# A change to a kernel

A Trainium2 kernel in raw Bass. Each change is traced through the code before it is run; then its result is given, and at the end why.

## The inputs

From the reference program:

~~~python
D_MODEL = 1024
BATCH = 1
SEQ = 128
DEPTH = 2
DEC_BATCH = 1
DEC_SEQ = 256
PAST_LEN = 128
GRID_W = 64
N_HEADS = 8
N_KV_HEADS = 2
HEAD_DIM = 64
GQA_GROUP = N_HEADS // N_KV_HEADS
AXIS_ROPE_DIM = HEAD_DIM // 2
ROPE_THETA = 10000.0
Q_BLOCK = 128
ATT_Q = N_HEADS * HEAD_DIM
ATT_KV = N_KV_HEADS * HEAD_DIM
CONV_CH = 512
CONV_K = 31
FOURIER_GROUPS = 4
FOURIER_GROUP_CH = 128
FOURIER_CH = FOURIER_GROUPS * FOURIER_GROUP_CH
SGU_GROUPS = 4
SGU_GROUP_CH = 128
SGU_CH = SGU_GROUPS * SGU_GROUP_CH
CHUNK = 128
FFN_DIM = 2816
N_SUBLAYERS = 3
N_MOD = 3 * N_SUBLAYERS
EVEN_IN = ATT_Q + 2 * ATT_KV + 2 * CONV_CH
EVEN_OUT = ATT_Q + CONV_CH
ODD_IN = FOURIER_CH + 2 * SGU_CH
ODD_OUT = FOURIER_CH + SGU_CH
N_EVEN = (DEPTH + 1) // 2
N_ODD = DEPTH // 2
RMS_EPS = 1e-6
LN_EPS = 1e-5
kernel_name = 'hybrid_diffusion_prefix_trunk_step'
_drawn_inputs = setup_inputs
def setup_inputs(seed: int = 0) -> dict:
    key = jax.random.key(seed)
    ks = jax.random.split(key, 25)
    def nrm(k, shape, s):
        return jax.random.normal(k, shape, jnp.float32) * s
    return {
        'x_prompt': nrm(ks[0], (BATCH, SEQ, D_MODEL), 1.0),
        'x_sample': nrm(ks[1], (DEC_BATCH, DEC_SEQ, D_MODEL), 1.0),
        'cache_k': nrm(ks[2], (DEC_BATCH, N_EVEN, PAST_LEN, N_KV_HEADS, HEAD_DIM), 1.0),
        'cache_v': nrm(ks[3], (DEC_BATCH, N_EVEN, PAST_LEN, N_KV_HEADS, HEAD_DIM), 1.0),
        'c': nrm(ks[4], (DEC_BATCH, D_MODEL), 1.0),
        'c_ctx': nrm(ks[5], (D_MODEL,), 1.0),
        'w_mod': nrm(ks[6], (DEPTH, D_MODEL, N_MOD * D_MODEL), 0.3 * D_MODEL ** -0.5),
        'b_mod': nrm(ks[7], (DEPTH, N_MOD * D_MODEL), 0.01),
        'norm_g': 1.0 + nrm(ks[8], (DEPTH, N_SUBLAYERS, D_MODEL), 0.05),
        'ffn_w_in': nrm(ks[9], (DEPTH, 2, D_MODEL, 2 * FFN_DIM), D_MODEL ** -0.5),
        'ffn_w_out': nrm(ks[10], (DEPTH, 2, FFN_DIM, D_MODEL), FFN_DIM ** -0.5),
        'ev_w_in': nrm(ks[11], (N_EVEN, D_MODEL, EVEN_IN), D_MODEL ** -0.5),
        'ev_w_out': nrm(ks[12], (N_EVEN, EVEN_OUT, D_MODEL), EVEN_OUT ** -0.5),
        'q_norm_g': 1.0 + nrm(ks[13], (N_EVEN, HEAD_DIM), 0.05),
        'k_norm_g': 1.0 + nrm(ks[14], (N_EVEN, HEAD_DIM), 0.05),
        'conv_w': nrm(ks[15], (N_EVEN, CONV_K, CONV_CH), CONV_K ** -0.5),
        'conv_b': nrm(ks[16], (N_EVEN, CONV_CH), 0.01),
        'conv_norm_g': 1.0 + nrm(ks[17], (N_EVEN, CONV_CH), 0.05),
        'conv_norm_b': nrm(ks[18], (N_EVEN, CONV_CH), 0.01),
        'od_w_in': nrm(ks[19], (N_ODD, D_MODEL, ODD_IN), D_MODEL ** -0.5),
        'od_w_out': nrm(ks[20], (N_ODD, ODD_OUT, D_MODEL), ODD_OUT ** -0.5),
        'sgu_norm_g': 1.0 + nrm(ks[21], (N_ODD, SGU_CH), 0.05),
        'sgu_norm_b': nrm(ks[22], (N_ODD, SGU_CH), 0.01),
        'sgu_w': nrm(ks[23], (N_ODD, SGU_GROUPS, CHUNK, CHUNK), CHUNK ** -0.5),
        'sgu_b': 1.0 + nrm(ks[24], (N_ODD, SGU_GROUPS, CHUNK), 0.01),
    }
def setup_inputs(seed=0):
    import zlib
    import numpy as np
    out = dict(_drawn_inputs(seed))
    spreads = {}
    factors = {'cache_k': 8.0,
     'cache_v': 8.0,
     'b_mod': 3.836,
     'q_norm_g': 8.0,
     'conv_b': 8.0,
     'conv_norm_g': 8.0,
     'conv_norm_b': 8.0,
     'sgu_norm_g': 8.0,
     'sgu_norm_b': 8.0,
     'sgu_b': 8.0}
    for name, (base, spread) in spreads.items():
        noise = np.random.default_rng([zlib.crc32(name.encode()), seed]).standard_normal(out[name].shape)
        drawn = base * np.exp(spread * noise) if base else spread * noise
        out[name] = __import__('jax').numpy.asarray(drawn.astype(out[name].dtype))
    for name, factor in factors.items():
        out[name] = (out[name] * factor).astype(out[name].dtype)
    return out
~~~

## The kernel

This version passes the check below. Parts that the changes do not touch are left out, as marked.

~~~python
from contextlib import ExitStack
import numpy as np
import concourse.bass as bass
import concourse.mybir as mybir
FP32 = mybir.dt.float32
F32R = mybir.dt.float32r
ALU = mybir.AluOpType
ACT = mybir.ActivationFunctionType
AX = mybir.AxisListType
P = 128
D_MODEL, CTX, LAT, PAST = 1024, 128, 256, 128
TOK = CTX + LAT
TT = TOK // P
SEGS = [(0, 0, CTX), (1, CTX, TOK)]
KT = D_MODEL // P
FFN = 2816
FT = FFN // P
HEADS, KV_HEADS, HD = 8, 2, 64
QT = HEADS * HD // P
GRID_W, THETA = 64, 10000.0
CONV_CH, CONV_K = 512, 31
CT = CONV_CH // P
PADW = CONV_K // 2
PAD_AT = [PADW, 2 * PADW + CTX]
PAD_N = 3 * PADW + TOK
CONV_N = PAD_N - (CONV_K - 1)
CONV_AT = [0, CTX + PADW]
N_MOD = 9
N_SUB = 6
MODT = N_MOD * KT
RMS_EPS, LN_EPS = 1e-6, 1e-5
EARLY_TAPS = 3
POOL_TILES, TAP_BUFS = [0, 3], 2
DVE_TILES = [1, 2]
RING = 3
MRING = 3
UNIT = 2048
HALF = UNIT // 2
FFN_OUT_UNITS = FT // 2
FFN_UNITS = FT + FFN_OUT_UNITS
M0_UNITS, M1_UNITS = 11, 10
_sizes = [FFN_UNITS, M0_UNITS, FFN_UNITS, FFN_UNITS, M1_UNITS, FFN_UNITS]
UNIT0 = [sum(_sizes[:i]) for i in range(6)]
UNITS = sum(_sizes)
PAIR = 2 * P
PAIR_TILES = 2
GROUPS_FIRST = 3
LOOPS = (FT - 1) // RING
MOD_LOOPS = {0: LOOPS, 2: LOOPS, 3: LOOPS - 1, 5: 0}
MOD_EXTRA = {0: 1, 2: 0, 3: 0, 5: 0}
GROUP0, _p = {}, GROUPS_FIRST
for _s in (0, 2, 3, 5):
    GROUP0[_s] = _p
    _p += MOD_LOOPS[_s] + MOD_EXTRA[_s]
assert _p * MRING == 2 * MODT // PAIR_TILES
LAYER_PAIRS = MODT // PAIR_TILES
FFN_OF = {0: (0, 0), 2: (0, 1), 3: (1, 0), 5: (1, 1)}
COND_ROWS = 32
COND_AT = 2 * (MRING - 1)
A_BMOD, A_NORM_G, A_ROWS = 0, MODT, MODT + N_SUB * KT
B_BMOD, B_CONV_B = 0, MODT
B_CN_G, B_CN_B, B_SN_G, B_SN_B = (B_CONV_B + CT * i for i in range(1, 5))
B_QG = B_CONV_B + 5 * CT
B_KG, B_ROWS = B_QG + 1, B_QG + 2
R_SWAP, R_COS, R_SIN, R_N = 0, P, P + LAT, P + 2 * LAT
F_CH, F_LAT, F_CTX, F_N = 0, 2 * P, 2 * P + 4 * LAT, 2 * P + 4 * LAT + 2 * P
def shape_constants():
    ident = np.eye(P, dtype=np.float32)
    swap = ident.reshape(P // 2, 2, P)[:, ::-1].reshape(P, P)
    t = np.arange(LAT)
    row, col = (t // GRID_W).astype(np.float32), (t % GRID_W).astype(np.float32)
    half = HD // 2
    freq = (1.0 / np.float32(THETA) ** (np.arange(0, half, 2, dtype=np.float32) / np.float32(half))).astype(np.float32)
    ang = np.concatenate([row[:, None] * freq, col[:, None] * freq], axis=-1)
    cos = np.repeat(np.cos(ang), 2, axis=1).T
    sin = np.repeat(np.sin(ang), 2, axis=1).T * np.tile([-1.0, 1.0], half)[:, None]
    rope = np.concatenate([swap, np.tile(cos, (2, 1)), np.tile(sin, (2, 1))], axis=1)
    def dft(n):
        a = 2 * np.pi * (np.outer(np.arange(n), np.arange(n)) % n) / n
        return np.cos(a), np.sin(a)
    cc, cs = dft(P)
    lc, ls = dft(LAT)
    lat = np.concatenate([lc[0:P], -ls[0:P], lc[P:], -ls[P:]], axis=1)
    fourier = np.concatenate([cc, cs, lat, cc, -cs], axis=1)
    return (ident, np.ascontiguousarray(rope, dtype=np.float32), np.ascontiguousarray(fourier, dtype=np.float32))
def weight_units(ffn_w_in, ffn_w_out, ev_w_in, ev_w_out, od_w_in, od_w_out):
    units = np.empty((UNITS, P, 2, HALF), np.float32)
    def column_tiles(u, w, tiles):
        for h, t in enumerate(tiles):
            units[u, :, h] = w[:, t * P:(t + 1) * P].reshape(KT, P, P).transpose(1, 0, 2).reshape(P, HALF)
    def out_block(u, w, kt0, d0):
        for h in range(2):
            block = w[(kt0 + 2 * h) * P:(kt0 + 2 * h + 2) * P, d0 * P:(d0 + 4) * P]
            units[u, :, h] = block.reshape(2, P, 4 * P).transpose(1, 0, 2).reshape(P, HALF)
    for s in (0, 2, 3, 5):
        layer, which = FFN_OF[s]
        for t in range(FT):
            column_tiles(UNIT0[s] + t, ffn_w_in[layer, which], (t, FT + t))
        for t in range(FFN_OUT_UNITS):
            rows = ffn_w_out[layer, which, 2 * t * P:(2 * t + 2) * P]
            units[UNIT0[s] + FT + t] = rows.reshape(2, P, HALF).transpose(1, 0, 2)
    a0 = HEADS * HD // P + 2 * KV_HEADS * HD // P
    tiles = [(a0, a0 + CT), (a0 + 1, a0 + CT + 1), (4, 5), (0, 1), (2, 3), (a0 + 2, a0 + CT + 2), (a0 + 3, a0 + CT + 3)]
    for j, pair in enumerate(tiles):
        column_tiles(UNIT0[1] + j, ev_w_in[0], pair)
    for j, (kt0, d0) in enumerate(((0, 0), (0, 4), (4, 0), (4, 4))):
        out_block(UNIT0[1] + CT + 3 + j, ev_w_out[0], kt0, d0)
    for j, base in enumerate((8, 10, 0, 2, 4, 6)):
        column_tiles(UNIT0[4] + j, od_w_in[0], (base, base + 1))
    for j, (kt0, d0) in enumerate(((0, 4), (0, 0), (4, 0), (4, 4))):
        out_block(UNIT0[4] + 6 + j, od_w_out[0], kt0, d0)
    return units.reshape(UNITS, P, UNIT)
def modulation_pairs(w_mod):
    w = w_mod.reshape(2, KT, P, LAYER_PAIRS, PAIR).transpose(0, 3, 2, 1, 4)
    return np.ascontiguousarray(w, dtype=np.float32).reshape(2 * LAYER_PAIRS, P, UNIT)
def build(nc, x_prompt, x_sample, cache_k, cache_v, c, c_ctx, b_mod, norm_g,
          q_norm_g, k_norm_g, conv_w, conv_b, conv_norm_g, conv_norm_b,
          sgu_norm_g, sgu_norm_b, sgu_w, sgu_b, k_ident, k_rope, k_fourier, w_units, w_pairs,
          y_prompt, y_sample, new_cache_k, new_cache_v):
    ctx = ExitStack()
    with ctx:
        def sb(name, shape, dt=FP32, stack=ctx):
            return stack.enter_context(nc.sbuf_tensor(name, shape, dt))
        def sem(name):
            return ctx.enter_context(nc.semaphore(name))
# ... lines 126 to 128 left out
        m_raw = sb("m_raw", [P, MRING, UNIT])
# ... lines 130 to 141 left out
        mod_cols = sb("mod_cols", [P, 2 * MODT, 2])
# ... lines 143 to 200 left out
        ps = ctx.enter_context(nc.psum_tensor("ps", [P, 8, 512], FP32))
# ... lines 202 to 204 left out
        unit_done = sem("unit_done")
        mod_in = [sem(f"mod_in{i}") for i in range(MRING)]
        mod_used = sem("mod_used")
        part_copied = sem("part_copied")
        cols_done = sem("cols_done")
        cols_copied = sem("cols_copied")
        const_in, cond_in, x_in = sem("const_in"), sem("cond_in"), sem("x_in")
# ... lines 212 to 249 left out
        def slot(u):
            return u % RING
        def probs(m):
            return e_sig if m % 2 else prob
        def conv_sum():
            return rot[:].rearrange("p a b -> p (a b)")[:, 0:CONV_N]
        @block.sync
        def _(sp):
            def load_unit(u, i=0):
                sp.wait_ge(lo_done, u + 1 + RING * i)
                sp.dma_start(w_raw[:, slot(u), :].unsqueeze(1),
                             w_units[bass.ds(u + i * RING, 1)].rearrange("u p n -> p u n")).then_inc(raw_in[slot(u)], 16)
            def load_pair(group, b, i=0):
                sp.wait_ge(mod_used, MRING * group + b + 1 + MRING * i)
                sp.dma_start(m_raw[:, b, :].unsqueeze(1),
                             w_pairs[bass.ds(MRING * group + b + i * MRING, 1)].rearrange("u p n -> p u n")
                             ).then_inc(mod_in[b], 16)
            def load_ffn(s):
                u0, g0 = UNIT0[s], GROUP0[s]
                if s == 0:
                    for pair in range(MRING, MRING * GROUPS_FIRST):
                        if pair == MRING * GROUPS_FIRST - 2:
                            load_unit(u0)
                        load_pair(pair // MRING, pair % MRING)
                else:
                    load_unit(u0)
                load_unit(u0 + 1)
                load_unit(u0 + 2)
                mods = MOD_LOOPS[s]
                rounds = min(mods, LOOPS - 1)
                done = 0
                for n, with_mods in ((rounds, True), (LOOPS - 1 - rounds, False)):
                    if n > 0:
                        with sp.Fori(0, n) as i:
                            for b in range(RING):
                                load_unit(u0 + 3 + RING * done + b, i)
                                if with_mods:
                                    load_pair(g0 + done, b, i)
                        done += n
                for b in range(RING):
                    load_unit(u0 + 3 + RING * done + b)
                    if mods == LOOPS:
                        load_pair(g0 + done, b)
                if MOD_EXTRA[s]:
                    for b in range(MRING):
                        load_pair(g0 + mods, b)
                with sp.Fori(0, (FFN_OUT_UNITS - 2) // RING) as i:
                    for b in range(RING):
                        load_unit(u0 + FT + 2 + b, i)
            sp.dma_start(ident[:], k_ident).then_inc(const_in, 16)
            sp.dma_start(cond_rows[0:KT, :], c_ctx.rearrange("(r n) -> r n", n=P)).then_inc(cond_in, 16)
            sp.dma_start(cond_rows[KT:2 * KT, :], c[0].rearrange("(r n) -> r n", n=P)).then_inc(cond_in, 16)
            for b in range(MRING):
                load_pair(0, b)
            sp.dma_start(x_nat[:, 0, :], x_prompt[0]).then_inc(x_in, 16)
            sp.dma_start(x_nat[:, 1:TT, :], x_sample[0].rearrange("(a p) n -> p a n", p=P)).then_inc(x_in, 16)
            load_ffn(0)
            u = UNIT0[1]
            for n in range(5):
                load_unit(u + n)
            sp.wait_ge(a_ready, 2 * KT)
            sp.wait_ge(unit_done, RING + UNIT0[1])
            for dst, src in ((rope[:], k_rope), (ck_nat[:], cache_k[0, 0].rearrange("t g d -> t (g d)")),
                             (v_nat[:, TT, :], cache_v[0, 0].rearrange("t g d -> t (g d)"))):
                sp.dma_start(dst, src).then_inc(e_in, 16)
            for n in range(5, M0_UNITS):
                load_unit(u + n)
# ... lines 317 to 319 left out
            for j in range(M1_UNITS):
                load_unit(u + j)
                if j == 3:
                    sp.wait_ge(a_ready, 5 * KT)
                    sp.wait_ge(unit_done, RING + u)
                    for dst, src in ((fourier[:], k_fourier), (ws_nat[:], sgu_w[0].rearrange("g p q -> p g q"))):
                        sp.dma_start(dst, src).then_inc(o_in, 16)
                    for g in range(CT):
                        sp.dma_start(bs[:, g, :], sgu_b[0, g:g + 1, :].to_broadcast([P, P])).then_inc(o_in, 16)
            load_ffn(5)
            for tt in range(TT):
                sp.wait_ge(out_c, tt + 1)
                dst = y_prompt[0] if tt == 0 else y_sample[0, (tt - 1) * P:tt * P, :]
                sp.dma_start(dst, x_nat[:, tt, :]).then_inc(out_done, 16)
            sp.wait_ge(out_done, 16 * TT)
            sp.wait_ge(cache_out, 32)
        @block.gpsimd
        def _(pool):
# ... lines 338 to 340 left out
            def add_squares(n):
                for d in range(1, ADDED):
# ... lines 343 to 345 left out
                    first = n_sq[:, 0, :] if d == 1 else n_acc[:]
                    nc.gpsimd.tensor_tensor(n_acc[:], first, n_sq[:, d, :], ALU.add).then_inc(acc_done, 1)
            add_squares(0)
            add_squares(1)
# ... lines 350 to 388 left out
        def _(act):
# ... lines 390 to 408 left out
            def split(u, i=0):
                act.wait_ge(raw_in[slot(u)], 16 * (u // RING + 1) + 16 * i)
                act.wait_ge(unit_done, u + 1 + RING * i)
                nc.scalar.activation(w_hi[:, slot(u), :], w_raw[:, slot(u), :], ACT.Copy).then_inc(hi_done, 1)
            def preload(n, func):
                nc.scalar.activation(warm[:, n:n + 1], ones[:, 0:1], func)
            def norm_stats(n):
                preload(n, ACT.Sqrt)
                for d in range(KT):
                    act.wait_ge(x_ready, KT * n + d + 1)
                    nc.scalar.activation(n_sq[:, d, :], x[:, d, :], ACT.Square).then_inc(sq_done, 1)
                act.wait_ge(ms_done, n + 1)
                nc.scalar.activation(stat[:, 4:4 + TT], stat[:, 0:TT], ACT.Sqrt).then_inc(root_done, 1)
            def norm(n):
                for d in range(KT):
                    for cnd, lo, hi in SEGS:
                        act.wait_ge(full_done, 2 * (KT * n + d) + cnd + 1)
                        nc.scalar.activation(a_hi[:, d, lo:hi], n_full[:, d, lo:hi], ACT.Identity,
                                             bias=m_shift[:, n, d, cnd:cnd + 1]).then_inc(a_hi_done, 1)
            def ffn(s):
                u0, f = UNIT0[s], FFN_AT[s]
                def step(t, b, i):
                    split(u0 + t + 2, i)
                    act.wait_ge(unit_done, RING + u0 + t + 1 + RING * i)
                    act.wait_ge(h_ready, FT * f + t + 1 + RING * i)
                    nc.scalar.activation(glu[:, 0, :], ps[:, 2 * b, 0:TOK], ACT.Silu).then_inc(silu_done, 1)
                    act.wait_ge(prod_done, RING + FT * f + t + 1 + RING * i)
                    nc.scalar.activation(h_hi[:, bass.ds(t + RING * i, 1), :], glu[:],
                                         ACT.Copy).then_inc(h_hi_done, 1)
                step(0, 0, 0)
                with act.Fori(0, LOOPS) as i:
                    for b in range(RING):
                        step(1 + b, (1 + b) % RING, i)
                split(u0 + FT + 2)
                ahead = min(FFN_UNITS - FT - 2, UNITS - (u0 + FT + 3))
                with act.Fori(0, ahead // RING) as i:
                    for b in range(RING):
                        split(u0 + FT + 3 + b, i)
                for b in range(ahead // RING * RING, ahead):
                    split(u0 + FT + 3 + b)
                if s < 5:
                    split(u0 + FFN_UNITS + 1)
# ... lines 451 to 457 left out
            split(0)
            norm(0)
            split(1)
            ffn(0)
            norm_stats(1)
            norm(1)
            u = UNIT0[1]
# ... lines 465 to 469 left out
            def tap_products(m, k0, k1):
                j = POOL_TILES[m]
                for k in range(k0, k1):
# ... lines 473 to 480 left out
                    if n >= TAP_BUFS:
                        act.wait_ge(tap_added, n + 1 - TAP_BUFS)
                    nc.scalar.activation(taps_buf[:, n % TAP_BUFS, :], src, ACT.Copy, scale=w).then_inc(tap_ready, 1)
            split(u + 2)
            sigmoid(0, 0)
# ... lines 486 to 488 left out
            for n in range(2, 5):
# ... lines 490 to 492 left out
                for h in range(2):
# ... lines 494 to 497 left out
                    if tile is not None:
                        act.wait_ge(qk_copied, m + 1)
                        nc.scalar.activation(qk_sq[:, tile, :], dst, ACT.Square).then_inc(qk_sq_done, 1)
            act.wait_ge(e_t, 1)
            nc.scalar.activation(v_nat[:, 0:TT, :], ps[:, 3, 0:TOK].rearrange("p (a b) -> p a b", a=TT),
# ... lines 503 to 521 left out
            def mix_high(j):
                nc.scalar.activation(a_hi[:, j, :], ps[:, j % 2, 0:TOK], ACT.Copy).then_inc(mix_hi, 1)
# ... lines 524 to 632 left out
        def _(dve):
            self_n = [0]
            def mark(ins):
                ins.then_inc(dve_self, 1)
                self_n[0] += 1
                return self_n[0]
            def split(u, i=0):
                dve.wait_ge(hi_done, u + 1 + RING * i)
                nc.vector.tensor_tensor(w_lo[:, slot(u), :], w_raw[:, slot(u), :], w_hi[:, slot(u), :].bitcast(FP32),
                                        ALU.subtract).then_inc(lo_done, 1)
            def part_copy(g, i=0):
                dve.wait_ge(mod_used, MRING * (g + 2) + MRING * i)
                if g:
                    dve.wait_ge(cols_done, g + i)
                nc.vector.tensor_copy(mod_part[:], ps[:, 6, 0:PAIR]).then_inc(part_copied, 1)
            def cols_copy(g, i=0):
                dve.wait_ge(cols_done, g + 1 + i)
                n = MRING * PAIR_TILES
                dst = mod_cols[:, bass.ds(n * g + n * i, n), :].rearrange("p (a q) c -> p q a c", a=MRING)
                nc.vector.tensor_copy(dst, ps[:, 7, 0:2 * n].rearrange("p (q a c) -> p q a c", q=PAIR_TILES, a=MRING)
                                      ).then_inc(cols_copied, 1)
            def groups(tiles):
                return -(-tiles // (MRING * PAIR_TILES))
            def bias(s, which):
                layer, m = s // 3, 3 * (s % 3) + which
                v, base = (vec_a, A_BMOD) if layer == 0 else (vec_b, B_BMOD)
                return v[:, base + m * KT:base + (m + 1) * KT].unsqueeze(2).to_broadcast([P, KT, 2])
            def raw_mod(s, which):
                t = (s // 3) * MODT + (3 * (s % 3) + which) * KT
                return mod_cols[:, t:t + KT, :]
            def modulation_in(s):
                dve.wait_ge(rows_c, 2)
                dve.wait_ge(cols_copied, 1 + groups((3 * s + 2) * KT))
                mark(nc.vector.tensor_tensor(m_shift[:, s], raw_mod(s, 0), bias(s, 0), ALU.add))
                dve.wait_ge(dve_self, mark(nc.vector.tensor_tensor(m_scale[:, s], raw_mod(s, 1), bias(s, 1), ALU.add)))
                g = vec_a[:, A_NORM_G + s * KT:A_NORM_G + (s + 1) * KT].unsqueeze(2).to_broadcast([P, KT, 2])
                dve.wait_ge(dve_self, mark(nc.vector.scalar_tensor_tensor(
                    m_scale[:, s], m_scale[:, s], 1.0, g, ALU.add, ALU.mult)))
            def modulation_gate(s):
                dve.wait_ge(cols_copied, 1 + groups(3 * (s + 1) * KT))
                n = mark(nc.vector.tensor_tensor(m_gate[:, s], raw_mod(s, 2), bias(s, 2), ALU.add))
                dve.wait_ge(dve_self, n)
                if s % 3 != 1:
                    dve.wait_ge(dve_self, mark(nc.vector.tensor_scalar(m_gate[:, s], m_gate[:, s], 0.5, None, ALU.mult)))
            def residual(s, d):
                for cnd, lo, hi in SEGS:
                    ins = nc.vector.scalar_tensor_tensor(x[:, d, lo:hi], ps[:, d, lo:hi], m_gate[:, s, d, cnd:cnd + 1],
                                                         x[:, d, lo:hi], ALU.mult, ALU.add)
                ins.then_inc(x_ready, 1)
            def norm_stats(n, unit=None):
                if unit is not None:
                    split(unit)
                dve.wait_ge(stat_done, n + 1)
                nc.vector.tensor_scalar(stat[:, 0:TT], ps[:, 0, 0:TT], 1.0 / D_MODEL, RMS_EPS,
                                        ALU.mult, ALU.add).then_inc(ms_done, 1)
                dve.wait_ge(root_done, n + 1)
                dve.wait_ge(dve_self, mark(nc.vector.reciprocal(stat[:, 8:8 + TT], stat[:, 4:4 + TT])))
                nc.vector.tensor_tensor(n_diag[:], ident[:].unsqueeze(1).to_broadcast([P, TT, P]),
                                        stat[:, 8:8 + TT].unsqueeze(2).to_broadcast([P, TT, P]), ALU.mult).then_inc(diag_done, 1)
            def norm(n):
                bank = BC_BANK[n]
                dve.wait_ge(bc_done, n + 1)
                for d in range(KT + 1):
                    if d < KT:
                        for cnd, lo, hi in SEGS:
                            nc.vector.scalar_tensor_tensor(n_full[:, d, lo:hi], ps[:, bank, lo:hi],
                                                           m_scale[:, n, d, cnd:cnd + 1], x[:, d, lo:hi],
                                                           ALU.mult, ALU.mult).then_inc(full_done, 1)
                    if d >= 1:
                        e = d - 1
                        for cnd, lo, hi in SEGS:
                            dve.wait_ge(a_hi_done, 2 * (KT * n + e) + cnd + 1)
                            ins = nc.vector.scalar_tensor_tensor(a_lo[:, e, lo:hi], n_full[:, e, lo:hi],
                                                                 m_shift[:, n, e, cnd:cnd + 1],
                                                                 a_hi[:, e, lo:hi].bitcast(FP32), ALU.add, ALU.subtract)
                        ins.then_inc(a_ready, 1)
            def ffn(s):
                u0, f, g0 = UNIT0[s], FFN_AT[s], GROUP0[s]
                def step(t, b, i, group):
                    split(u0 + t + 2, i)
                    if group is not None:
                        part_copy(group, i)
                    dve.wait_ge(silu_done, FT * f + t + 1 + RING * i)
                    nc.vector.tensor_tensor(glu[:, 0, :], glu[:, 0, :], ps[:, 2 * b + 1, 0:TOK],
                                            ALU.mult).then_inc(prod_done, 1)
                    dve.wait_ge(h_hi_done, FT * f + t + 1 + RING * i)
                    nc.vector.tensor_tensor(h_lo[:, bass.ds(t + RING * i, 1), :], glu[:],
                                            h_hi[:, bass.ds(t + RING * i, 1), :].bitcast(FP32),
                                            ALU.subtract).then_inc(h_ready, 1)
                    if group is not None:
                        cols_copy(group, i)
                step(0, 0, 0, None)
                done = 0
                for n, mod in ((MOD_LOOPS[s], True), (LOOPS - MOD_LOOPS[s], False)):
                    if n:
                        with dve.Fori(0, n) as i:
                            for b in range(RING):
                                t = 1 + RING * done + b
                                step(t, (1 + b) % RING, i, g0 if mod and b == RING - 1 else None)
                        done += n
                for g in range(g0 + MOD_LOOPS[s], g0 + MOD_LOOPS[s] + MOD_EXTRA[s]):
                    part_copy(g)
                    cols_copy(g)
                split(u0 + FT + 2)
                ahead = min(FFN_UNITS - FT - 2, UNITS - (u0 + FT + 3))
                with dve.Fori(0, ahead // RING) as i:
                    for b in range(RING):
                        split(u0 + FT + 3 + b, i)
                for b in range(ahead // RING * RING, ahead):
                    split(u0 + FT + 3 + b)
                modulation_gate(s)
                for d in range(KT):
                    if d < KT - 1:
                        dve.wait_ge(y_done, (KT - 1) * f + M_Y[s] + d + 1)
                    else:
                        dve.wait_ge(unit_done, RING + u0 + FFN_UNITS)
                    residual(s, d)
                if s < 5:
                    modulation_in(s + 1)
# ... lines 752 to 810 left out
            NS = 2 * TT * (QT + 1)
# ... lines 812 to 856 left out
            def mix_low(j, src):
                dve.wait_ge(mix_hi, j + 1)
                nc.vector.tensor_tensor(a_lo[:, j, :], src, a_hi[:, j, :].bitcast(FP32), ALU.subtract).then_inc(mix_ready, 1)
# ... lines 860 to 946 left out
            for g in range(CT):
# ... lines 948 to 952 left out
                dve.wait_ge(o_copied, 12)
                nc.vector.tensor_tensor(o_sq[:, g, :], o_sq[:, g, :], o_u[:, g, :], ALU.mult).then_inc(o_bias, 1)
            for g in range(CT):
                dve.wait_ge(mix_hi, 2 * QT + 2 * CT + g + 1)
# ... lines 957 to 972 left out
        def _(pe):
            mm = nc.tensor.matmul
            def three(out, whi, wlo, mhi, mlo, start, stop):
                mm(out, whi, mhi, start=start, stop=False)
                mm(out, whi, mlo, start=False, stop=False)
                return mm(out, wlo, mhi, start=False, stop=stop)
            def tile_of(w, u, n):
                return w[:, slot(u), n * P:(n + 1) * P]
            def in_unit(u, banks, i=0):
                pe.wait_ge(lo_done, RING + u + 1 + RING * i)
                for k in range(KT):
                    for h in range(2):
                        ins = three(ps[:, banks + h, 0:TOK], tile_of(w_hi, u, h * KT + k), tile_of(w_lo, u, h * KT + k),
                                    a_hi[:, k, :], a_lo[:, k, :], k == 0, k == KT - 1)
                ins.then_inc(unit_done, 1)
            def first_units(u, banks, n, together=True, between=None):
                if not together:
                    for k in range(KT):
                        pe.wait_ge(a_ready, KT * n + k + 1)
                        if k == 0:
                            pe.wait_ge(lo_done, RING + u + 1)
                        for h in range(2):
                            ins = three(ps[:, banks[0] + h, 0:TOK], tile_of(w_hi, u, h * KT + k),
                                        tile_of(w_lo, u, h * KT + k), a_hi[:, k, :], a_lo[:, k, :], k == 0, k == KT - 1)
                    ins.then_inc(unit_done, 1)
                    if between is not None:
                        between()
                    in_unit(u + 1, banks[1])
                    return
                for m in range(2):
                    pe.wait_ge(lo_done, RING + u + m + 1)
                for k in range(KT):
                    pe.wait_ge(a_ready, KT * n + k + 1)
                    for m in range(2):
                        for h in range(2):
                            ins = three(ps[:, banks[m] + h, 0:TOK], tile_of(w_hi, u + m, h * KT + k),
                                        tile_of(w_lo, u + m, h * KT + k), a_hi[:, k, :], a_lo[:, k, :], k == 0, k == KT - 1)
                        if k == KT - 1:
                            ins.then_inc(unit_done, 1)
            def mod_sums(g, b, i=0):
                pe.wait_ge(mod_in[b], 16 * (g + 1) + 16 * i)
                for k in range(KT):
                    j = k % 4
                    ins = mm(ps[32 * j:32 * j + 32, 6, 0:PAIR], cond[:, k, COND_AT - 2 * b:COND_AT - 2 * b + COND_ROWS],
                             m_raw[:, b, k * PAIR:(k + 1) * PAIR], start=b == 0 and k < 4, stop=b == MRING - 1 and k >= 4)
                ins.then_inc(mod_used, 1)
            def mod_columns(g, i=0):
                pe.wait_ge(part_copied, g + 2 + i)
                pe.wait_ge(cols_copied, g + 1 + i)
                n = 2 * MRING
                for q in range(PAIR_TILES):
                    ins = mm(ps[:, 7, q * n:(q + 1) * n], mod_part[:, q * P:(q + 1) * P], mod_pick[:], start=True, stop=True)
                ins.then_inc(cols_done, 1)
            def token_sums(out, src, k, last):
                for tt in range(TT):
                    ins = mm(out[:, tt:tt + 1], src[:, tt * P:(tt + 1) * P], ones[:, 0:1], start=(k == 0 and tt == 0),
                             stop=last, skip_group_check=True)
                return ins
            def spread(bank, diag):
                for tt in range(TT):
                    ins = mm(ps[:, bank, tt * P:(tt + 1) * P], ones[:], diag[:, tt, :], start=True, stop=True)
                return ins
            def norm_sums(n):
                for d in range(ADDED, KT):
                    pe.wait_ge(sq_done, KT * n + d + 1)
                    token_sums(ps[:, 0, :], n_sq[:, d, :], d - ADDED, False)
                pe.wait_ge(acc_done, (ADDED - 1) * (n + 1))
                token_sums(ps[:, 0, :], n_acc[:], 1, True).then_inc(stat_done, 1)
            def norm_spread(n):
                pe.wait_ge(diag_done, n + 1)
                spread(BC_BANK[n], n_diag).then_inc(bc_done, 1)
            def norm(n):
                norm_sums(n)
                norm_spread(n)
            def ffn(s):
                u0, f, g0 = UNIT0[s], FFN_AT[s], GROUP0[s]
                mods = MOD_LOOPS[s]
                def step(t, i, pair):
                    if pair is not None:
                        mod_sums(*pair, i)
                    pe.wait_ge(prod_done, FT * f + t + 1 + RING * i)
                    in_unit(u0 + t, 2 * (t % RING), i)
                    if pair is not None and pair[1] == MRING - 1:
                        mod_columns(pair[0], i)
                if s == 0:
                    first_units(u0, (0, 2), s, False, lambda: mod_sums(g0, 0))
                else:
                    if mods:
                        mod_sums(g0, 0)
                    first_units(u0, (0, 2), s)
                rounds = LOOPS - 1 if mods in (0, LOOPS) else mods - 1
                with pe.Fori(0, rounds) as i:
                    step(2, i, (g0, 1) if mods else None)
                    step(3, i, (g0, 2) if mods else None)
                    step(4, i, (g0 + 1, 0) if mods else None)
                for r in range(rounds, LOOPS):
                    step(2 + RING * r, 0, (g0 + r, 1) if r < mods else None)
                    step(3 + RING * r, 0, (g0 + r, 2) if r < mods else None)
                    if r < LOOPS - 1:
                        step(4 + RING * r, 0, (g0 + r + 1, 0) if r + 1 < mods else None)
                for g in range(g0 + MOD_LOOPS[s], g0 + MOD_LOOPS[s] + MOD_EXTRA[s]):
                    for b in range(MRING):
                        mod_sums(g, b)
                    mod_columns(g)
                def out_unit(u, t, i, first=False):
                    pe.wait_ge(lo_done, RING + u + 1 + RING * i)
                    for h in range(2):
                        fm = bass.ds(2 * t + h + 2 * RING * i, 1)
                        mhi, mlo = h_hi[:, fm, :], h_lo[:, fm, :]
                        for d in (2, 3, 4, 5, 6, 7, 0, 1) if first else range(KT):
                            if first and h == 0 and d in (2, 4, 0):
                                pe.wait_ge(prod_done, RING + FT * f + FT - {2: 2, 4: 1, 0: 0}[d])
                            if first and h == 0 and d == 6 and mods:
                                pe.wait_ge(cols_copied, 1 + g0 + mods + MOD_EXTRA[s])
                            ins = three(ps[:, d:d + 1, 0:TOK], tile_of(w_hi, u, h * KT + d), tile_of(w_lo, u, h * KT + d),
                                        mhi, mlo, first and h == 0, False)
                    ins.then_inc(unit_done, 1)
                pe.wait_ge(h_ready, 1 + FT * f + 2)
                out_unit(u0 + FT, 0, 0, True)
                pe.wait_ge(h_ready, 1 + FT * (f + 1))
                with pe.Fori(0, (FFN_OUT_UNITS - 2) // RING) as i:
                    for b in range(RING):
                        out_unit(u0 + FT + 1 + b, 1 + b, i)
                u = u0 + FFN_UNITS - 1
                pe.wait_ge(lo_done, RING + u + 1)
                for d in range(KT):
                    for h in range(2):
                        ft = FT - 2 + h
                        ins = three(ps[:, d, 0:TOK], tile_of(w_hi, u, h * KT + d), tile_of(w_lo, u, h * KT + d),
                                    h_hi[:, ft, :], h_lo[:, ft, :], False, h == 1)
                    ins.then_inc(y_done if d < KT - 1 else unit_done, 1)
            def proj_out(u, kt0, d0, last, ready, beside=None):
                pe.wait_ge(lo_done, RING + u + 1)
                for d in range(4):
# ... lines 1107 to 1248 left out
            def variances(m, sq, bank):
                pe.wait_ge(ln_added, (CT - 1) * (m + 1))
                token_sums(ps[:, bank, :], sq[:, 0, :], 0, True).then_inc(ln_stat, 1)
# ... lines 1252 to 1335 left out
FFN_AT = {0: 0, 2: 1, 3: 2, 5: 3}
M_Y = {0: 0, 2: 6, 3: 6, 5: 12}
O_BANK = [0, 2, 6, 0, 2, 6]
O_ZBANK = [0, 1, 2, 3, 5, 0]
O_VBANK = [7, 1, 2]
GLU_BANK = [0, 6, 4, 6]
QKV_BANK = {2: 2, 3: 4, 4: 0}
BC_BANKS = [0, 1, 2, 3, 7]
SWAP_BANKS = [(0, 2, 2), (2, 4, 0), (4, 5, 1)]
ADDED = KT - 2
SCORE_BANK = [4, 2]
PAIR_STEPS = QT * TT
BC_BANK = [5, 5, 7, 7, 7, 7]
_INS = ["x_prompt", "x_sample", "cache_k", "cache_v", "c", "c_ctx", "b_mod", "norm_g", "q_norm_g", "k_norm_g",
        "conv_w", "conv_b", "conv_norm_g", "conv_norm_b", "sgu_norm_g", "sgu_norm_b", "sgu_w", "sgu_b"]
_PROJECTIONS = ["ffn_w_in", "ffn_w_out", "ev_w_in", "ev_w_out", "od_w_in", "od_w_out"]
_OUTS = [(1, CTX, D_MODEL), (1, LAT, D_MODEL), (1, 1, CTX, KV_HEADS, HD), (1, 1, CTX, KV_HEADS, HD)]
def kernel(**inputs):
# ... lines 1354 to 1357 left out
    named.update(zip(("k_ident", "k_rope", "k_fourier"), shape_constants()))
    named["w_units"] = weight_units(*(np.asarray(inputs[n]) for n in _PROJECTIONS))
    named["w_pairs"] = modulation_pairs(np.asarray(inputs["w_mod"]))
    arrays, args = {}, []
    for name, a in named.items():
        arrays[f"in_{name}"] = a
        args.append(nc.dram_tensor(f"in_{name}", a.shape, mybir.dt.from_np(a.dtype), kind="ExternalInput").ap())
    for i, shape in enumerate(_OUTS):
        args.append(nc.dram_tensor(f"out_{i}", shape, FP32, kind="ExternalOutput").ap())
# ... lines 1367 to 1370 left out
~~~

## The check

Each version is built for the chip and then run in the instruction-level simulator with its race detector on. The run must end, and the outputs must be finite and agree with the reference within bounds. A version can fail by a data race, a semaphore race, a deadlock, NaN or inf, wrong values, a read of memory that it has not written, or a refusal by the build. The simulator fills memory that was never written with NaN and refuses most reads of bytes that still belong to an earlier tile. The race detector takes semaphore waits and drains, with what follows from them, as order. Queue order serves between TensorE's matmuls and transposes, except in the row-tile case below; on another engine it does not order a compute instruction's write after an earlier compute instruction's read, whatever the distance. It also counts as data races, when nothing orders them, two engines on one PSUM bank and 32-partition quadrant, reads included; two matmuls from different row tiles of one tiling mode into one bank and quadrant; and two Pool instructions in which different Q7 cores both read or both write the same 16 partitions, the cores being counted from each operand's start partition. A wait on an engine's compute instruction covers its earlier compute instructions. Most reads of SBUF or PSUM bytes last written under another tensor's name are refused, padding included.

## Change 1, to the kernel above

~~~diff
--- before.py
+++ after.py
@@ -46,13 +46,16 @@
 PAIR_TILES = 2
 GROUPS_FIRST = 3
 LOOPS = (FT - 1) // RING
-MOD_LOOPS = {0: LOOPS, 2: LOOPS, 3: LOOPS - 1, 5: 0}
-MOD_EXTRA = {0: 1, 2: 0, 3: 0, 5: 0}
-GROUP0, _p = {}, GROUPS_FIRST
+FIRST_TILES = MRING * GROUPS_FIRST * PAIR_TILES
+MOD_TILES = 2 * MODT - FIRST_TILES
+TILES_BEFORE = {0: 3, 2: 0, 3: 0, 5: 2}
+TILE_LOOPS = {0: LOOPS, 2: LOOPS, 3: LOOPS, 5: 2}
+TILES_OUT = {0: [3, 3] + [2] * 8, 2: [2] + [1] * 9, 3: [3] + [2] * 8 + [0], 5: [0] * 10}
+TILE0, _t = {}, 0
 for _s in (0, 2, 3, 5):
-    GROUP0[_s] = _p
-    _p += MOD_LOOPS[_s] + MOD_EXTRA[_s]
-assert _p * MRING == 2 * MODT // PAIR_TILES
+    TILE0[_s] = _t
+    _t += TILES_BEFORE[_s] + MRING * TILE_LOOPS[_s] + sum(TILES_OUT[_s])
+assert _t == MOD_TILES and MRING == RING
 LAYER_PAIRS = MODT // PAIR_TILES
 FFN_OF = {0: (0, 0), 2: (0, 1), 3: (1, 0), 5: (1, 1)}
 COND_ROWS = 32
@@ -111,11 +114,15 @@
         out_block(UNIT0[4] + 6 + j, od_w_out[0], kt0, d0)
     return units.reshape(UNITS, P, UNIT)
 def modulation_pairs(w_mod):
-    w = w_mod.reshape(2, KT, P, LAYER_PAIRS, PAIR).transpose(0, 3, 2, 1, 4)
-    return np.ascontiguousarray(w, dtype=np.float32).reshape(2 * LAYER_PAIRS, P, UNIT)
+    n = MRING * GROUPS_FIRST
+    w = w_mod[0, :, 0:n * PAIR].reshape(KT, P, n, PAIR).transpose(2, 1, 0, 3)
+    return np.ascontiguousarray(w, dtype=np.float32).reshape(n, P, UNIT)
+def modulation_rows(w_mod):
+    w = w_mod.transpose(0, 2, 1).reshape(2 * MODT, P, D_MODEL)[FIRST_TILES:]
+    return np.ascontiguousarray(w, dtype=np.float32)
 def build(nc, x_prompt, x_sample, cache_k, cache_v, c, c_ctx, b_mod, norm_g,
           q_norm_g, k_norm_g, conv_w, conv_b, conv_norm_g, conv_norm_b,
-          sgu_norm_g, sgu_norm_b, sgu_w, sgu_b, k_ident, k_rope, k_fourier, w_units, w_pairs,
+          sgu_norm_g, sgu_norm_b, sgu_w, sgu_b, k_ident, k_rope, k_fourier, w_units, w_pairs, w_rows,
           y_prompt, y_sample, new_cache_k, new_cache_v):
     ctx = ExitStack()
     with ctx:
@@ -205,6 +212,9 @@
         unit_done = sem("unit_done")
         mod_in = [sem(f"mod_in{i}") for i in range(MRING)]
         mod_used = sem("mod_used")
+        tile_in = [sem(f"tile_in{i}") for i in range(MRING)]
+        half_used, tile_used = sem("half_used"), sem("tile_used")
+        rows_in, silu_rows = sem("rows_in"), sem("silu_rows")
         part_copied = sem("part_copied")
         cols_done = sem("cols_done")
         cols_copied = sem("cols_copied")
@@ -253,6 +263,12 @@
             return e_sig if m % 2 else prob
         def conv_sum():
             return rot[:].rearrange("p a b -> p (a b)")[:, 0:CONV_N]
+        def mod_rows(b):
+            return m_raw[:, b, 0:D_MODEL]
+        def cond_row(cnd):
+            return m_raw[:, cnd, D_MODEL:UNIT]
+        def row_products():
+            return m_raw[:, 2, D_MODEL:UNIT]
         @block.sync
         def _(sp):
             def load_unit(u, i=0):
@@ -264,8 +280,13 @@
                 sp.dma_start(m_raw[:, b, :].unsqueeze(1),
                              w_pairs[bass.ds(MRING * group + b + i * MRING, 1)].rearrange("u p n -> p u n")
                              ).then_inc(mod_in[b], 16)
+            def load_tile(n, i=0):
+                if n >= MRING:
+                    sp.wait_ge(tile_used, n - MRING + 1 + MRING * i)
+                sp.dma_start(mod_rows(n % MRING).unsqueeze(1),
+                             w_rows[bass.ds(n + MRING * i, 1)].rearrange("t p n -> p t n")).then_inc(tile_in[n % MRING], 16)
             def load_ffn(s):
-                u0, g0 = UNIT0[s], GROUP0[s]
+                u0, n = UNIT0[s], TILE0[s]
                 if s == 0:
                     for pair in range(MRING, MRING * GROUPS_FIRST):
                         if pair == MRING * GROUPS_FIRST - 2:
@@ -275,27 +296,29 @@
                     load_unit(u0)
                 load_unit(u0 + 1)
                 load_unit(u0 + 2)
-                mods = MOD_LOOPS[s]
-                rounds = min(mods, LOOPS - 1)
+                if s == 0:
+                    sp.wait_ge(mod_used, MRING * (GROUPS_FIRST + 1))
+                    for cnd, src in enumerate((c_ctx.unsqueeze(0), c)):
+                        sp.dma_start(cond_row(cnd), src.to_broadcast([P, D_MODEL])).then_inc(rows_in, 16)
+                for _ in range(TILES_BEFORE[s]):
+                    load_tile(n)
+                    n += 1
                 done = 0
-                for n, with_mods in ((rounds, True), (LOOPS - 1 - rounds, False)):
-                    if n > 0:
-                        with sp.Fori(0, n) as i:
+                for rounds, with_tiles in ((TILE_LOOPS[s], True), (LOOPS - TILE_LOOPS[s], False)):
+                    if rounds:
+                        with sp.Fori(0, rounds) as i:
                             for b in range(RING):
                                 load_unit(u0 + 3 + RING * done + b, i)
-                                if with_mods:
-                                    load_pair(g0 + done, b, i)
-                        done += n
-                for b in range(RING):
-                    load_unit(u0 + 3 + RING * done + b)
-                    if mods == LOOPS:
-                        load_pair(g0 + done, b)
-                if MOD_EXTRA[s]:
-                    for b in range(MRING):
-                        load_pair(g0 + mods, b)
-                with sp.Fori(0, (FFN_OUT_UNITS - 2) // RING) as i:
-                    for b in range(RING):
-                        load_unit(u0 + FT + 2 + b, i)
+                                if with_tiles:
+                                    load_tile(n + b, i)
+                        done += rounds
+                n += MRING * TILE_LOOPS[s]
+                for j, tiles in enumerate(TILES_OUT[s]):
+                    if j < FFN_OUT_UNITS - 2:
+                        load_unit(u0 + FT + 2 + j)
+                    for _ in range(tiles):
+                        load_tile(n)
+                        n += 1
             sp.dma_start(ident[:], k_ident).then_inc(const_in, 16)
             sp.dma_start(cond_rows[0:KT, :], c_ctx.rearrange("(r n) -> r n", n=P)).then_inc(cond_in, 16)
             sp.dma_start(cond_rows[KT:2 * KT, :], c[0].rearrange("(r n) -> r n", n=P)).then_inc(cond_in, 16)
@@ -458,6 +481,9 @@
             split(0)
             norm(0)
             split(1)
+            act.wait_ge(rows_in, 32)
+            for cnd in range(2):
+                nc.scalar.activation(cond_row(cnd), cond_row(cnd), ACT.Silu).then_inc(silu_rows, 1)
             ffn(0)
             norm_stats(1)
             norm(1)
@@ -651,8 +677,18 @@
                 dst = mod_cols[:, bass.ds(n * g + n * i, n), :].rearrange("p (a q) c -> p q a c", a=MRING)
                 nc.vector.tensor_copy(dst, ps[:, 7, 0:2 * n].rearrange("p (q a c) -> p q a c", q=PAIR_TILES, a=MRING)
                                       ).then_inc(cols_copied, 1)
-            def groups(tiles):
-                return -(-tiles // (MRING * PAIR_TILES))
+            def mod_tile(n, i=0):
+                dve.wait_ge(tile_in[n % MRING], 16 * (n // MRING + 1) + 16 * i)
+                if n:
+                    dve.wait_ge(half_used, n + MRING * i)
+                for cnd, out, done in ((0, row_products(), half_used), (1, mod_rows(n % MRING), tile_used)):
+                    nc.vector.scalar_tensor_tensor(
+                        out, mod_rows(n % MRING), 1.0, cond_row(cnd), ALU.mult, ALU.mult,
+                        accum_out=mod_cols[:, bass.ds(FIRST_TILES + n + MRING * i, 1), cnd]).then_inc(done, 1)
+            def mod_ready(tiles):
+                dve.wait_ge(cols_copied, 1 + GROUPS_FIRST)
+                if tiles > FIRST_TILES:
+                    dve.wait_ge(tile_used, tiles - FIRST_TILES)
             def bias(s, which):
                 layer, m = s // 3, 3 * (s % 3) + which
                 v, base = (vec_a, A_BMOD) if layer == 0 else (vec_b, B_BMOD)
@@ -662,14 +698,14 @@
                 return mod_cols[:, t:t + KT, :]
             def modulation_in(s):
                 dve.wait_ge(rows_c, 2)
-                dve.wait_ge(cols_copied, 1 + groups((3 * s + 2) * KT))
+                mod_ready((3 * s + 2) * KT)
                 mark(nc.vector.tensor_tensor(m_shift[:, s], raw_mod(s, 0), bias(s, 0), ALU.add))
                 dve.wait_ge(dve_self, mark(nc.vector.tensor_tensor(m_scale[:, s], raw_mod(s, 1), bias(s, 1), ALU.add)))
                 g = vec_a[:, A_NORM_G + s * KT:A_NORM_G + (s + 1) * KT].unsqueeze(2).to_broadcast([P, KT, 2])
                 dve.wait_ge(dve_self, mark(nc.vector.scalar_tensor_tensor(
                     m_scale[:, s], m_scale[:, s], 1.0, g, ALU.add, ALU.mult)))
             def modulation_gate(s):
-                dve.wait_ge(cols_copied, 1 + groups(3 * (s + 1) * KT))
+                mod_ready(3 * (s + 1) * KT)
                 n = mark(nc.vector.tensor_tensor(m_gate[:, s], raw_mod(s, 2), bias(s, 2), ALU.add))
                 dve.wait_ge(dve_self, n)
                 if s % 3 != 1:
@@ -707,11 +743,9 @@
                                                                  a_hi[:, e, lo:hi].bitcast(FP32), ALU.add, ALU.subtract)
                         ins.then_inc(a_ready, 1)
             def ffn(s):
-                u0, f, g0 = UNIT0[s], FFN_AT[s], GROUP0[s]
-                def step(t, b, i, group):
+                u0, f, n = UNIT0[s], FFN_AT[s], TILE0[s]
+                def step(t, b, i, tile):
                     split(u0 + t + 2, i)
-                    if group is not None:
-                        part_copy(group, i)
                     dve.wait_ge(silu_done, FT * f + t + 1 + RING * i)
                     nc.vector.tensor_tensor(glu[:, 0, :], glu[:, 0, :], ps[:, 2 * b + 1, 0:TOK],
                                             ALU.mult).then_inc(prod_done, 1)
@@ -719,27 +753,28 @@
                     nc.vector.tensor_tensor(h_lo[:, bass.ds(t + RING * i, 1), :], glu[:],
                                             h_hi[:, bass.ds(t + RING * i, 1), :].bitcast(FP32),
                                             ALU.subtract).then_inc(h_ready, 1)
-                    if group is not None:
-                        cols_copy(group, i)
+                    if tile is not None:
+                        mod_tile(tile, i)
+                if s == 0:
+                    dve.wait_ge(silu_rows, 2)
+                for _ in range(TILES_BEFORE[s]):
+                    mod_tile(n)
+                    n += 1
                 step(0, 0, 0, None)
                 done = 0
-                for n, mod in ((MOD_LOOPS[s], True), (LOOPS - MOD_LOOPS[s], False)):
-                    if n:
-                        with dve.Fori(0, n) as i:
+                for rounds, with_tiles in ((TILE_LOOPS[s], True), (LOOPS - TILE_LOOPS[s], False)):
+                    if rounds:
+                        with dve.Fori(0, rounds) as i:
                             for b in range(RING):
-                                t = 1 + RING * done + b
-                                step(t, (1 + b) % RING, i, g0 if mod and b == RING - 1 else None)
-                        done += n
-                for g in range(g0 + MOD_LOOPS[s], g0 + MOD_LOOPS[s] + MOD_EXTRA[s]):
-                    part_copy(g)
-                    cols_copy(g)
-                split(u0 + FT + 2)
-                ahead = min(FFN_UNITS - FT - 2, UNITS - (u0 + FT + 3))
-                with dve.Fori(0, ahead // RING) as i:
-                    for b in range(RING):
-                        split(u0 + FT + 3 + b, i)
-                for b in range(ahead // RING * RING, ahead):
-                    split(u0 + FT + 3 + b)
+                                step(1 + RING * done + b, (1 + b) % RING, i, n + b if with_tiles else None)
+                        done += rounds
+                n += MRING * TILE_LOOPS[s]
+                for j, tiles in enumerate(TILES_OUT[s]):
+                    if u0 + FT + 2 + j < UNITS:
+                        split(u0 + FT + 2 + j)
+                    for _ in range(tiles):
+                        mod_tile(n)
+                        n += 1
                 modulation_gate(s)
                 for d in range(KT):
                     if d < KT - 1:
@@ -985,7 +1020,7 @@
                         ins = three(ps[:, banks + h, 0:TOK], tile_of(w_hi, u, h * KT + k), tile_of(w_lo, u, h * KT + k),
                                     a_hi[:, k, :], a_lo[:, k, :], k == 0, k == KT - 1)
                 ins.then_inc(unit_done, 1)
-            def first_units(u, banks, n, together=True, between=None):
+            def first_units(u, banks, n, together=True):
                 if not together:
                     for k in range(KT):
                         pe.wait_ge(a_ready, KT * n + k + 1)
@@ -995,8 +1030,6 @@
                             ins = three(ps[:, banks[0] + h, 0:TOK], tile_of(w_hi, u, h * KT + k),
                                         tile_of(w_lo, u, h * KT + k), a_hi[:, k, :], a_lo[:, k, :], k == 0, k == KT - 1)
                     ins.then_inc(unit_done, 1)
-                    if between is not None:
-                        between()
                     in_unit(u + 1, banks[1])
                     return
                 for m in range(2):
@@ -1045,35 +1078,16 @@
                 norm_sums(n)
                 norm_spread(n)
             def ffn(s):
-                u0, f, g0 = UNIT0[s], FFN_AT[s], GROUP0[s]
-                mods = MOD_LOOPS[s]
-                def step(t, i, pair):
-                    if pair is not None:
-                        mod_sums(*pair, i)
+                u0, f = UNIT0[s], FFN_AT[s]
+                def step(t, i):
                     pe.wait_ge(prod_done, FT * f + t + 1 + RING * i)
                     in_unit(u0 + t, 2 * (t % RING), i)
-                    if pair is not None and pair[1] == MRING - 1:
-                        mod_columns(pair[0], i)
-                if s == 0:
-                    first_units(u0, (0, 2), s, False, lambda: mod_sums(g0, 0))
-                else:
-                    if mods:
-                        mod_sums(g0, 0)
-                    first_units(u0, (0, 2), s)
-                rounds = LOOPS - 1 if mods in (0, LOOPS) else mods - 1
-                with pe.Fori(0, rounds) as i:
-                    step(2, i, (g0, 1) if mods else None)
-                    step(3, i, (g0, 2) if mods else None)
-                    step(4, i, (g0 + 1, 0) if mods else None)
-                for r in range(rounds, LOOPS):
-                    step(2 + RING * r, 0, (g0 + r, 1) if r < mods else None)
-                    step(3 + RING * r, 0, (g0 + r, 2) if r < mods else None)
-                    if r < LOOPS - 1:
-                        step(4 + RING * r, 0, (g0 + r + 1, 0) if r + 1 < mods else None)
-                for g in range(g0 + MOD_LOOPS[s], g0 + MOD_LOOPS[s] + MOD_EXTRA[s]):
-                    for b in range(MRING):
-                        mod_sums(g, b)
-                    mod_columns(g)
+                first_units(u0, (0, 2), s, s != 0)
+                with pe.Fori(0, LOOPS - 1) as i:
+                    for b in range(RING):
+                        step(2 + b, i)
+                for t in range(2 + RING * (LOOPS - 1), FT):
+                    step(t, 0)
                 def out_unit(u, t, i, first=False):
                     pe.wait_ge(lo_done, RING + u + 1 + RING * i)
                     for h in range(2):
@@ -1082,8 +1096,6 @@
                         for d in (2, 3, 4, 5, 6, 7, 0, 1) if first else range(KT):
                             if first and h == 0 and d in (2, 4, 0):
                                 pe.wait_ge(prod_done, RING + FT * f + FT - {2: 2, 4: 1, 0: 0}[d])
-                            if first and h == 0 and d == 6 and mods:
-                                pe.wait_ge(cols_copied, 1 + g0 + mods + MOD_EXTRA[s])
                             ins = three(ps[:, d:d + 1, 0:TOK], tile_of(w_hi, u, h * KT + d), tile_of(w_lo, u, h * KT + d),
                                         mhi, mlo, first and h == 0, False)
                     ins.then_inc(unit_done, 1)
@@ -1358,6 +1370,7 @@
     named.update(zip(("k_ident", "k_rope", "k_fourier"), shape_constants()))
     named["w_units"] = weight_units(*(np.asarray(inputs[n]) for n in _PROJECTIONS))
     named["w_pairs"] = modulation_pairs(np.asarray(inputs["w_mod"]))
+    named["w_rows"] = modulation_rows(np.asarray(inputs["w_mod"]))
     arrays, args = {}, []
     for name, a in named.items():
         arrays[f"in_{name}"] = a
~~~

### Trace

1. Hunks in order.
- Constants: `FIRST_TILES`, `MOD_TILES`, `TILES_BEFORE`, `TILE_LOOPS`, `TILES_OUT`, `TILE0` replace `MOD_LOOPS`, `MOD_EXTRA`, `GROUP0`.
- `modulation_pairs` keeps 9 pairs; `modulation_rows` gives a transposed `w_rows`, a new `build` argument.
- Semaphores: `tile_in` x3, `half_used`, `tile_used`, `rows_in`, `silu_rows`.
- Views of `m_raw`: `mod_rows(b)` (first 1024 columns of slot b), `cond_row(0/1)` (last 1024 of slots 0, 1), `row_products()` (last 1024 of slot 2).
- sync: `load_tile`, two broadcast loads, rewritten `load_ffn`.
- scalar: two in-place Silu on `cond_row`.
- vector: `mod_tile`, `mod_ready`, rewritten `ffn`; `groups` goes.
- tensor: modulation work leaves `ffn`, with the `cols_copied` wait before banks 6 and 7.
- host: `w_rows` is supplied.

2. Do the counts close? `FIRST_TILES` = 3·3·2 = 18 and `MOD_TILES` = 144−18 = 126. `LOOPS` = 21//3 = 7. s=0: 3+21+22 = 46. s=2: 0+21+11 = 32. s=3: 0+21+19 = 40. s=5: 2+6+0 = 8. The sum is 126, so the assert holds. `TILE0` is 0, 46, 78, 118.

3. Host layout. `w_mod` (2,1024,9216) transposed is (2,9216,1024), reshaped to (144,128,1024): tile t, partition p is output column 128t+p, the place `raw_mod` reads. `w_mod[0, :, 0:2304]` cut into 9 pairs gives the same first nine blocks as before. The values line up.

4. Loading of slots. sync waits `mod_used` >= 3·4 = 12 before the broadcasts. `part_copy(2)` waits for the same 12, so all nine `mod_sums` have read `m_raw` by then. The tile loads follow on the same queue after that wait, so no DMA overwrites a live pair. `rows_in` reaches 32 only with both DMAs landed, and scalar waits for 32. vector waits `silu_rows` >= 2 before the first `mod_tile`. Every byte of `cond_row` and `mod_rows` read is therefore written first.

5. Could that wait deadlock? scalar reaches `act.wait_ge(rows_in, 32)` after `norm(0)`, which needs `modulation_in(0)`, which needs `cols_copied` >= 4, hence all three groups. The broadcasts depend on nothing later, since `load_unit(u0+1)` and `load_unit(u0+2)` use initially free slots. Closed.

6. Unit order. Vector's out loop splits u0+24+j for j = 0..9, guarded by `< UNITS`; the old code split ten as well, and nine for s=5. sync loads j = 0..8, old 3·3 = 9. Tiles 44 and 45 (s=0, j=9) are loaded after `tile_used` >= 42 and 43, that is tiles 41 and 42, consumed at j=7 and j=8, before vector blocks in `split(u0+33)`. Unit u0+33 is loaded right afterwards. In the main loop, first trip, tile 3 waits `tile_used` >= 1; a middle trip i=3, b=1 loads tile 13 and waits for 11; the last, i=6, b=2, loads tile 23 and waits for 21. All come from earlier steps. No cycle is seen.

7. `mod_ready`, against tiles done on the in-order vector queue: in(2) needs 64−18 = 46 with 46 done; gate(2) 54 with 78; in(3) 70 with 78; gate(3) 78 with 118; in(5) 136−18 = 118 with 118 done; gate(5) 126 with 126. All are satisfiable, two of them exactly.

8. `mod_tile` semaphores between engines. Tile n waits `tile_in[n % 3]` at 16·(n//3+1), one load per step of its slot, and the reload of a slot waits for `tile_used` n−2, which follows the slot's previous second instruction. Only one load of a slot is in flight at a time, so partial counts cannot mix.

9. Now within vector. For tile 0 the loop issues:
 - cnd 0: out `row_products()`, reads `mod_rows(0)` and `cond_row(0)`, increments `half_used`.
 - cnd 1: out `mod_rows(n % MRING)`, that is `mod_rows(0)`, reads `mod_rows(0)` and `cond_row(1)`, increments `tile_used`.

 What orders the second's write of `m_raw[:, 0, 0:1024]` after the first's read of the same bytes? The only vector waits are `tile_in` and `if n: dve.wait_ge(half_used, n + MRING * i)`, both before the loop over cnd. With n=0 even that second wait is absent; with n=5 it asks for 5, meaning tiles 0..4, and not this tile's cnd 0, which makes the count 6. Between the two instructions there is no wait at all.

10. Does queue order serve? The check says that on an engine other than TensorE it does not order a write after an earlier read, whatever the distance. The Trainium skill's VectorE page likewise describes the DRAIN as a start-to-start gap and no data-visibility fence. The second instruction's own in-place read and write is one instruction and needs nothing, but its write against the preceding instruction's read is a pair of distinct instructions. No other engine's wait can intervene, since vector blocks on nothing between them. The pair is unordered on every schedule, for all 126 tiles.

11. The neighbouring pair: `row_products()` rewritten by tile n+1 waits `half_used` >= n+1, which covers tile n's cnd 0. The accumulator outputs go to different columns of `mod_cols`, and later reads wait `tile_used`, which covers the earlier cnd 0. The exposure is only `mod_rows`.

12. tensor. Steps: loop t = 2..19 in 6 trips, then 20 and 21; banks 2·(t%3) keep to 0..5. The removed `cols_copied` wait protected banks 6 and 7 in `out_unit`; the copies are now only of the first three groups, before ffn(0)'s vector work, and PE's `prod_done` wait covers vector's earlier instructions. That hazard is shut.

13. Legality. All operands are FP32 in SBUF, start at partition 0, and `accum_out` is `[P, 1]`. The skill does not say which operation combines the accumulator for this instruction; `ALU.mult` as the second operator leaves a small value or build doubt. Seven more semaphores stay below the 256 on the core, of which some are reserved. Left-out lines might still name `GROUP0` or `groups`, which cannot be judged.

14. Weighing: layout, counts, slot reuse and progress all close. The one certain fault is the write of `mod_rows(n % MRING)` by cnd 1 with no wait on cnd 0's read, met at the very first tile of ffn(0), ahead of any output comparison. The forecast is a data race on `m_raw`.

Verdict before the run: it fails with a data race (chance of passing: 10 in 100).

### Result

The version passed the check. It also gave the right result on a Trainium2 chip.

## Why change 1 passed

A near version failed with a data race:

~~~text
RaceCondition: Single-core race (core 0)
WRITE(m_raw) without proper synchronization with prior op WRITE(m_raw) which is DVE instruction #56, but this WRITE is only synchronized with DVE instructions through #50.
Prior Instruction I-2323 : DVE TensorScalarPtr wait:S[tile_in0]>=16 out=[dt.float32@m_raw_set+5120:[[6144, 128], [1, 1024]], dt.float32@mod_cols_set+36:[[288, 128], [2, 1]]] in=[dt.float32@m_raw_set:[[6144, 128], [1, 1024]], 1, dt.float32@m_raw_set+1024:[[6144, 128], [1, 1024]]] op0=AluOpType.mult reverse0=False op1=AluOpType.mult reverse1=False apply_transpose=False is_tensor_scalar_addr=False is_scalar_tensor_tensor=True is_tensor_tensor_scan=False negate_second_output=False 
[cut]
~~~

From that version to this one:

~~~diff
--- before.py
+++ after.py
@@ -214,5 +214,5 @@
         mod_used = sem("mod_used")
         tile_in = [sem(f"tile_in{i}") for i in range(MRING)]
-        tile_used = sem("tile_used")
+        half_used, tile_used = sem("half_used"), sem("tile_used")
         rows_in, silu_rows = sem("rows_in"), sem("silu_rows")
         part_copied = sem("part_copied")
@@ -680,9 +680,10 @@
             def mod_tile(n, i=0):
                 dve.wait_ge(tile_in[n % MRING], 16 * (n // MRING + 1) + 16 * i)
-                for cnd in range(2):
-                    ins = nc.vector.scalar_tensor_tensor(
-                        row_products(), mod_rows(n % MRING), 1.0, cond_row(cnd), ALU.mult, ALU.mult,
-                        accum_out=mod_cols[:, bass.ds(FIRST_TILES + n + MRING * i, 1), cnd])
-                ins.then_inc(tile_used, 1)
+                if n:
+                    dve.wait_ge(half_used, n + MRING * i)
+                for cnd, out, done in ((0, row_products(), half_used), (1, mod_rows(n % MRING), tile_used)):
+                    nc.vector.scalar_tensor_tensor(
+                        out, mod_rows(n % MRING), 1.0, cond_row(cnd), ALU.mult, ALU.mult,
+                        accum_out=mod_cols[:, bass.ds(FIRST_TILES + n + MRING * i, 1), cnd]).then_inc(done, 1)
             def mod_ready(tiles):
                 dve.wait_ge(cols_copied, 1 + GROUPS_FIRST)
~~~

The near version gave both products of a tile the output `row_products()`. Its message prints the earlier one: output at `m_raw_set+5120` (slot 2, column 1024), sum at `mod_cols_set+36` (column 18, cnd 0), so tile 0. The later write is cut off; likely it is that tile's cnd 1. It was covered only through DVE instruction #50, and the earlier write is #56. The message decides: DVE queue order does not order two writes to the same bytes.

Here cnd 1 writes `mod_rows(n % MRING)`, so `row_products()` has one writer per tile, and `dve.wait_ge(half_used, n + MRING * i)` orders tile n after the previous tile's cnd 0. A slot's reload waits for `tile_used`, and its next reader for `tile_in`.

The tightest place left is cnd 1's write over bytes that cnd 0 has just read, with no wait between them. The stated check says queue order does not cover that, yet no race was reported. Likely the cause is that cnd 1 reads exactly the bytes it overwrites, so its own read stands between; no run isolates this. The VectorE page warns of stale reads after writes and states nothing for this order. The chip run came out right, which is no guarantee.

The trace in hindsight. Step 10 went wrong, and with it the "one certain fault" and the forecast of step 14. They took cnd 0's read and cnd 1's write of `mod_rows(n % MRING)` as a certain race, and step 10 set aside the in-place operand with "is one instruction and needs nothing". It was assumed that the queue-order sentence is applied to a writer that itself reads the same whole range. The printed line has that form: for cnd 1 the output and the first input are both `mod_rows(n % MRING)`. This should at least have taken "certain" off the finding. Step 9's finding that no wait lies between the two is correct.

Step 11 rightly found the writes of `row_products()` ordered from tile to tile; these are the bytes on which the near version fails. Step 7's "two of them exactly" is a miscount: of the waits it lists, in(2) 46/46, in(5) 118/118 and gate(5) 126/126 are exact, three. The counts in steps 2, 6 and 8 hold. The doubt in step 13 about `ALU.mult` with `accum_out` did not materialise: the build accepted it and the values agreed.

To carry over. When successive VectorE instructions dump unused products into one scratch area, look for a completion wait between each two writes of it. Judge an in-place write over bytes the previous VectorE instruction read as a separate, less certain case.
